# A change to a kernel

A Trainium2 kernel in Tile for eight cores. Each change is traced through the code before it is run; then its result is given, and at the end why.

## The inputs

From the reference program:

~~~python
D_MODEL = 2048
BATCH = 1
SEQ = 512
DEPTH = 2
CHUNK = 64
N_META = 16
D_A = D_MODEL // 2
CONV_WIDTH = 31
H_B = 8
DH_B = D_MODEL // (2 * H_B)
D_C = D_MODEL // 8
H_IDX = 16
D_IDX = 64
TOPK_MAX = 256
Q_BLOCK = 128
N_BUCKETS = 32
MAX_DISTANCE = 128
D_MIX_EVEN = D_A + H_B * DH_B
EVEN_SPLITS = (D_A, D_A, D_A, H_B * DH_B, D_C, H_B * DH_B, H_IDX * D_IDX, D_IDX, H_IDX)
P_EVEN = sum(EVEN_SPLITS)
H_C = 16
DK_C = D_MODEL // H_C
DV_C = D_MODEL // H_C
D_REC = H_C * DK_C
N_EVEN = (DEPTH + 1) // 2
N_ODD = DEPTH // 2
RMS_EPS = 1e-6
LN_EPS = 1e-5
NEG_INF = -1e30
kernel_name = 'chunk_causal_hybrid_conv_dsa_hgrn2'
_drawn_inputs = setup_float32
def setup_float32(seed: int = 0) -> dict:
    key = jax.random.key(0)
    ks = jax.random.split(key, 20)
    nrm = lambda k, shape, s: jax.random.normal(k, shape, jnp.float32) * s
    return {
        'x': nrm(ks[0], (BATCH, SEQ, D_MODEL), 1.0),
        'meta_tokens': nrm(ks[1], (N_META, D_MODEL), 1.0),
        'norm_gain': 1.0 + nrm(ks[2], (DEPTH, D_MODEL), 0.02),
        'final_norm_gain': 1.0 + nrm(ks[3], (D_MODEL,), 0.02),
        'rel_bias_table': nrm(ks[4], (N_BUCKETS, H_B), 0.5),
        'w_in_even': nrm(ks[5], (N_EVEN, D_MODEL, P_EVEN), D_MODEL ** -0.5),
        'conv_w': nrm(ks[6], (N_EVEN, CONV_WIDTH, D_A), CONV_WIDTH ** -0.5),
        'conv_b': nrm(ks[7], (N_EVEN, D_A), 0.01),
        'conv_ln_gain': 1.0 + nrm(ks[8], (N_EVEN, D_A), 0.02),
        'conv_ln_bias': nrm(ks[9], (N_EVEN, D_A), 0.01),
        'kv_norm_gain': 1.0 + nrm(ks[10], (N_EVEN, D_C), 0.02),
        'w_uk': nrm(ks[11], (N_EVEN, H_B, D_C, DH_B), D_C ** -0.5),
        'w_uv': nrm(ks[12], (N_EVEN, H_B, D_C, DH_B), D_C ** -0.5),
        'w_out_even': nrm(ks[13], (N_EVEN, D_MIX_EVEN, D_MODEL), D_MIX_EVEN ** -0.5),
        'w_in_odd': nrm(ks[14], (N_ODD, D_MODEL, 4 * D_REC), D_MODEL ** -0.5),
        'lb_logits': nrm(ks[15], (DEPTH, D_REC), 0.1),
        'rec_norm_gain': 1.0 + nrm(ks[16], (N_ODD, D_REC), 0.02),
        'w_out_odd': nrm(ks[17], (N_ODD, D_REC, D_MODEL), D_REC ** -0.5),
    }
def setup_float32(seed=0):
    import zlib
    import numpy as np
    out = dict(_drawn_inputs(seed))
    spreads = {}
    factors = {'norm_gain': 2.893,
     'final_norm_gain': 8.64,
     'conv_b': 8.0,
     'conv_ln_gain': 31.73,
     'conv_ln_bias': 58.231,
     'kv_norm_gain': 8.0,
     'lb_logits': 8.0,
     'rec_norm_gain': 25.773}
    for name, (base, spread) in spreads.items():
        noise = np.random.default_rng([zlib.crc32(name.encode()), seed]).standard_normal(out[name].shape)
        drawn = base * np.exp(spread * noise) if base else spread * noise
        out[name] = __import__('jax').numpy.asarray(drawn.astype(out[name].dtype))
    for name, factor in factors.items():
        out[name] = (out[name] * factor).astype(out[name].dtype)
    return out
def setup_inputs():
    return {k: jnp.asarray(v).astype(jnp.bfloat16) for k, v in setup_float32(0).items()}
~~~

## The kernel

This version passes the check below. Parts that the changes do not touch are left out, as marked.

~~~python
import math
import ml_dtypes
import numpy as np
import concourse.bass as bass
from concourse import mybir
BF = mybir.dt.bfloat16
F32 = mybir.dt.float32
ALU = mybir.AluOpType
ACT = mybir.ActivationFunctionType
AX = mybir.AxisListType
T = 528
D = 2048
# ... lines 13 to 43 left out
class _Consts:
# ... lines 45 to 48 left out
    def add(self, name, a):
# ... lines 50 to 56 left out
def _consts():
    b = _Consts()
    b.add("id", np.eye(128, dtype=np.float32))
    b.add("ones", np.ones((128, 128), np.float32))
    rel = np.arange(VLEN) - 527
    oh = (np.arange(32)[:, None] == _bucket(rel)[None, :]).astype(np.float32)
    b.add("onehot", oh)
# ... lines 64 to 66 left out
    b.add("causal", np.concatenate([caus[:, :264], caus[:, 264:]], 0))
# ... lines 68 to 72 left out
    b.add("sel0", np.concatenate([sel, 0 * sel], 0))
    b.add("sel1", np.concatenate([0 * sel, sel], 0))
    s = np.arange(128)[:, None]
    t = np.arange(128)[None, :]
    for L in (64, 32, 16):
        b.add(f"lv{L}", ((s // (2 * L) == t // (2 * L)) & (s % (2 * L) < L) & (t % (2 * L) >= L)).astype(np.float32))
    b.add("leaf", ((s // 16 == t // 16) & (s <= t)).astype(np.float32))
    f = _Consts()
    f.add("id", np.eye(128, dtype=np.float32))
    f.add("ones", np.ones((128, 128), np.float32))
# ... lines 83 to 86 left out
    f.add("selab", sa.reshape(66, 256))
# ... lines 88 to 92 left out
    f.add("fold", fold.reshape(128, 256))
    f.add("swap", np.roll(np.eye(128, dtype=np.float32), 64, axis=0))
    return b, f
def kernel(tc, ins, outs):
    nc = tc.nc
    G = [list(range(8))]
    pid = nc.partition_id()
    V, S, P, PE = nc.vector, nc.scalar, nc.gpsimd, nc.tensor
# ... lines 101 to 116 left out
    def gather(cc_pool_dst, src, pat):
        with tc.collective(replica_groups=G, shared_outs=[cc_pool_dst], sems=1) as cc:
            inc = cc.remote_dma_broadcast_einops(cc_pool_dst, src, remote_sem=cc.sems[0], repeat=pat)
            cc.wait_inc(cc.sems[0], inc, acquire=[cc_pool_dst])
    def a2a(dst, src):
        with tc.collective(replica_groups=G, shared_outs=[dst], sems=1) as cc:
            inc = cc.remote_dma_broadcast_einops(dst, src, remote_sem=cc.sems[0], rearrange="R p S f -> S p R f")
            cc.wait_inc(cc.sems[0], inc, acquire=[dst])
    per = tc.sbuf_pool(name="per", bufs=1)
    per_p = per.__enter__()
    ar_cm = tc.sbuf_pool(name="arena", bufs=1)
    ar = ar_cm.__enter__()
    def A(name, shape, dt, off):
        return ar.tile(shape, dt, name=name, offset=off)
    psw_cm = tc.psum_pool(name="psw", bufs=2)
    psw = psw_cm.__enter__()
    pso_cm = tc.psum_pool(name="pso", bufs=4)
    pso = pso_cm.__enter__()
    def wide():
        return psw.tile([128, 2, 512], F32, name="wide", tag="wide")
    def one():
        return pso.tile([128, 512], F32, name="one", tag="one")
    def oneb():
        return pso.tile([128, 1024], BF, name="oneb", tag="one")
    cbt = per_p.tile([128, cb.n], BF, name="cbt")
    cft = per_p.tile([128, cf.n], F32, name="cft")
    def B(name, rows=None, lo=0, hi=None):
        o, r, n = cb.at[name]
        return cbt[: (rows or r), o + lo : o + (n if hi is None else hi)]
    def F(name, rows=None, lo=0, hi=None):
        o, r, n = cf.at[name]
        return cft[: (rows or r), o + lo : o + (n if hi is None else hi)]
    mh = per_p.tile([128, 8], F32, name="mh")
    pv = per_p.tile([128, 64], F32, name="pv")
    wout1 = per_p.tile([128, 16, 256], BF, name="wout1")
    win2 = [None] * 4
    h = per_p.tile([128, 2, T], F32, name="h")
    rh1 = per_p.tile([128, T], F32, name="rh1")
    rs1 = per_p.tile([128, 8], F32, name="rs1")
    hg = [per_p.tile([128, 2, n], BF, name=f"hg{i}") for i, (_, n) in enumerate(HALF)]
    def rstd_cols(ss, n, scale, eps, pool, nm, eng=None):
        v = pool.tile([128, 8], F32, name=nm + "_v")
        r = pool.tile([128, 8], F32, name=nm + "_r")
        (eng or V).tensor_scalar(v[:, :n], ss, scale, eps, ALU.mult, ALU.add)
        P.tensor_tensor(r[:, :n], v[:, :n], mh[:, :n], ALU.pow)
        return r
    def diag_rows(o, r, rows, pool, nm):
        dg_ = pool.tile([128, 128], F32, name=f"{nm}_dg", bufs=2)
        V.tensor_scalar(dg_[:rows, :rows], F("id", rows, hi=rows), r, None, ALU.mult)
        PE.matmul(o, F("ones", rows), dg_[:rows, :rows], start=True, stop=True)
    def diag_all(o16, o512, r, off, nm):
        dd = A(f"{nm}_dd", [128, 5, 128], F32, off)
        V.tensor_tensor(
            dd[:], F("id").unsqueeze(1).to_broadcast([128, 5, 128]), r.unsqueeze(2).to_broadcast([128, 5, 128]), ALU.mult
        )
        PE.matmul(o512, F("ones"), dd[:, 1:5], start=True, stop=True)
        PE.matmul(o16, F("ones", 16), dd[:16, 0, :16], start=True, stop=True)
    man = tc.manual_schedule()
    man.__enter__()
    with tc.sbuf_pool(name="l0", bufs=1) as l0:
        warm = l0.tile([1, 8], F32, name="warm")
        sso = l0.tile([128, 8], F32, name="sso")
        ub = l0.tile([128, 30 + T], BF, name="ub")
        V.memset(warm[:], 0.0)
# ... lines 181 to 190 stand in the diff
        nc.scalar.dma_start(out=prow0[:], in_=g0[0].rearrange("(k p) -> k p", p=128))
# ... lines 192 to 198 stand in the diff
        prm("cb", ins["conv_b"][:, :], 1)
        prm("lng", ins["conv_ln_gain"][:, :], 1)
        prm("lnb", ins["conv_ln_bias"][:, :], 1)
        def pc(name, i=0):
            return pv[:, NP[name] + i : NP[name] + i + 1]
        xt = [A(f"xt{n}", [128, D], BF, 4096 * n) for n in range(4)]
        mt = A("mt", [16, D], BF, 20864)
        wqi = A("wqi", [128, 16, 128], BF, 41856)
# ... lines 207 to 217 left out
                dma(out=wqi[:], in_=w1v[:, :, bass.ds(pid * 128 + 5376, 128)])
        dma(out=mt[:], in_=meta[:, :])
        dma(out=wkw[:], in_=w1v[:, :, 6400:6480])
        dma(out=cft[:], in_=cf_dram[:])
        wm = A("wm", [128, 5, 16, 128], BF, 112256)
        def load_wm(si):
            base = (0, 1024, 3072, 4352, 2048)[si]
            dma(out=wm[:, si], in_=w1v[:, :, bass.ds(pid * 128 + base, 128)])
# ... lines 226 to 231 stand in the diff
        for half in range(2):
            pt = oneb()
            for k in range(8):
                PE.transpose(pt[:, 66 * k : 66 * k + 66], xo[:, 128 * (8 * half + k) : 128 * (8 * half + k) + 128], B("id", 66, hi=66))
            V.tensor_copy(xoT[:, 8 * half : 8 * half + 8].rearrange("p a b -> p (a b)"), pt[:, :528])
        rso = rstd_cols(sso[:, 0:1], 1, 1.0 / D, 1e-6, l0, "rso")
        xT = A("xT", [128, 16, T], BF, 62336)
        def xtrans(n):
            if n < 4:
                for half in range(2):
                    pt = oneb()
                    for k in range(8):
                        kk = 8 * half + k
                        PE.transpose(pt[:, 128 * k : 128 * k + 128], xt[n][:, 128 * kk : 128 * kk + 128], B("id"))
                    dst = xT[:, 8 * half : 8 * half + 8, 16 + 128 * n : 144 + 128 * n]
                    srcv = pt[:].rearrange("p (a b) -> p a b", b=128)
                    if half == 0:
                        S.copy(dst, srcv)
                    else:
                        V.tensor_copy(dst, srcv)
            else:
                pt = oneb()
                for k in range(16):
                    PE.transpose(pt[:, 16 * k : 16 * k + 16], mt[:, 128 * k : 128 * k + 128], B("id", 16, hi=16))
                V.tensor_copy(xT[:, :, 0:16], pt[:, :256].rearrange("p (a b) -> p a b", b=16))
        gb_ = pv[:, 0:16].unsqueeze(2)
        def hilo(src, n, nm, o1, o2):
            prod = A(nm + "_pr", [128, 16, n], F32, o1)
            hl = A(nm + "_hl", [128, 2, 16, n], BF, o2)
            gb = gb_.to_broadcast([128, 16, n])
            def hi(q):
                ks_ = slice(8 * q, 8 * q + 8)
                V.tensor_tensor(prod[:, ks_], src[:, ks_], gb[:, ks_], ALU.mult)
                S.copy(hl[:, 0, ks_], prod[:, ks_])
            def lo(q):
                ks_ = slice(8 * q, 8 * q + 8)
                V.tensor_tensor(hl[:, 1, ks_], prod[:, ks_], hl[:, 0, ks_], ALU.subtract)
# ... lines 269 to 285 stand in the diff
        load_wm(0)
        load_wm(1)
        prm("lb", ins["lb_logits"].rearrange("a (k p) -> (a k) p", p=128), 4, nc.sync)
# ... lines 289 to 295 stand in the diff
        xtrans(2)
        lo(0)
        lo(1)
        xtrans(3)
        xtrans(4)
        pq = one()
# ... lines 302 to 311 stand in the diff
            F("id", 66, hi=66).unsqueeze(1).to_broadcast([66, 8, 66]),
# ... lines 313 to 330 stand in the diff
        kw = l0.tile([66, 80], F32, name="kw")
        kw0 = l0.tile([66, 80], F32, name="kw0")
        kn = l0.tile([66, 64], F32, name="kn")
# ... lines 334 to 344 stand in the diff
        V.tensor_tensor(khl[:, 1], kn[:].unsqueeze(1).to_broadcast([66, 2, 64]), khl[:, 0], ALU.subtract)
# ... lines 346 to 364 stand in the diff
        wab = l0.tile([128, 8], F32, name="wab")
        V.tensor_scalar(wsg[:], pw[:, :8], 0.0, 2.0, ALU.is_ge, ALU.mult)
# ... lines 367 to 399 stand in the diff
        wc = A("wc", [128, 16, 256], BF, 104064)
        dma(out=wc[:], in_=w1v[:, :, 4096:4352])
        load_wm(2)
        wuk = l0.tile([128, 2, 128], BF, name="wuk")
        dma(out=wuk[:], in_=ins["w_uk"][0][0].rearrange("(a p) d -> p a d", p=128))
        load_wm(3)
        load_wm(4)
        wuv = l0.tile([128, 8, 2, 128], BF, name="wuv")
        for hh in range(8):
            dma(out=wuv[:, hh], in_=ins["w_uv"][0][hh].rearrange("(a p) d -> p a d", p=128))
        dma(out=wout1[:], in_=ins["w_out_even"][0].rearrange("(k p) n -> p k n", p=128))
        for si, off in ((1, 62336), (0, 70528), (2, 41856), (3, 50048)):
            win2[si] = A(f"win2{si}", [128, 16, 256], BF, off)
# ... lines 413 to 431 stand in the diff
        kv = kall[:].rearrange("p r (a j) -> p r a j", a=2)
        acc = [A(f"acc{i}", [128, T], F32, 8192 + 2112 * i) for i in range(2)]
        for p in range(8):
            sp = wide()
            for half in range(2):
                o = sp[:, half, :264]
                rs = slice(4 * half, 4 * half + 4)
                PE.matmul(o, qbd[:, p, 0], kv[:, rs, 0], start=True, stop=False)
                PE.matmul(o, qbd[:, p, 1], kv[:, rs, 0], start=False, stop=False)
                PE.matmul(o, qbd[:, p, 0], kv[:, rs, 1], start=False, stop=True)
            rl = A(f"rl{p}", [128, T], F32, 12416 + 2112 * (p % 2))
            S.activation(v2(rl[:]), sp[:, :, :264], ACT.Relu, scale=wab[:, p : p + 1])
            if p == 0:
# ... lines 445 to 458 stand in the diff
                sc[:, :264],
                F("fold", lo=128 * half, hi=128 * half + 128),
                acc[1][:, 264 * half : 264 * half + 264],
# ... lines 462 to 471 stand in the diff
            for it in range(lo, hi):
                a = work[it % 2] if it else score
                b_ = work[(it + 1) % 2]
                V.max(out=m8[:, 8 * it : 8 * it + 8], in_=a[:])
                if it < 15:
                    V.match_replace(out=b_[:], in_to_replace=m8[:, 8 * it : 8 * it + 8], in_values=a[:], imm_value=MARK)
        topk_rounds(0, 3)
        V.scalar_tensor_tensor(ub[:, 30:], th[:], 1.0, tv[:], ALU.add, ALU.mult)
# ... lines 480 to 486 left out
        P.memset(ssc[:], 1.0)
        S.activation(craw[:], pcl[:66, :256], ACT.Copy, scale=rso[:66, 0:1])
        S.activation(junk2[:, :256], craw[:], ACT.Square, accum_out=ssc[:66, 0:1])
        rsc = rstd_cols(ssc[:, 0:1], 1, 1.0 / 256, 1e-6, l0, "rsc", P)
        cn = l0.tile([66, 256], BF, name="cn")
        S.activation(cn[:], craw[:], ACT.Copy, scale=rsc[:66, 0:1])
        pb0, pb1 = one(), one()
        PE.matmul(pb0[:8, :512], tab[:], B("onehot", hi=512), start=True, stop=True)
        PE.matmul(pb1[:8, : VLEN - 512], tab[:], B("onehot", lo=512), start=True, stop=True)
        vt = l0.tile([8, VLEN], BF, name="vt")
        S.copy(vt[:, :512], pb0[:8, :512])
        S.copy(vt[:, 512:], pb1[:8, : VLEN - 512])
# ... lines 499 to 509 left out
        pcv = wide()
        def conv_half(half):
            for i in range(31):
                PE.matmul(pcv[:, half, :264], dg[:, i], ub[:, i + 264 * half : i + 264 * half + 264], start=(i == 0), stop=(i == 30))
        conv_half(0)
        pct = oneb()
        cmine = l0.tile([128, 132], BF, name="cmine")
        for a in range(2):
            PE.transpose(pct[:, 66 * a : 66 * a + 66], cn[:, 128 * a : 128 * a + 128], B("id", 66, hi=66))
        for a in range(2):
            S.activation(cmine[:, 66 * a : 66 * a + 66], pct[:, 66 * a : 66 * a + 66], ACT.Copy, scale=pc("kvg", a))
        call = l0.tile([128, 8, 132], BF, name="call")
        with tc.collective(replica_groups=G, shared_outs=[call[:]], sems=1) as cc:
            inc = cc.remote_dma_broadcast_einops(call[:], cmine[:], remote_sem=cc.sems[0], repeat="R p f -> S p R f")
            for b in range(4):
                P.tensor_copy(bias[b][:], bst[b][:, bass.ds(7 - pid, WB[b])])
            P.tensor_copy(biasm[:], bstm[:, bass.ds(7 - pid, 16)])
            cc.wait_inc(cc.sems[0], inc, acquire=[call[:]])
        cT = A("cT", [128, 2, T], BF, 8192)
        cv = call[:].rearrange("p r (a j) -> p a j r", a=2)
        for a in range(2):
            S.copy(cT[:, a].rearrange("p (j r) -> p j r", r=8), cv[:, a])
        conv_half(1)
        uc = l0.tile([128, T], BF, name="uc")
        uq = l0.tile([128, T], BF, name="uq")
        S.activation(v2(uc[:]), pcv[:, :, :264], ACT.Identity, bias=pc("cb"))
        S.activation(uq[:], uc[:], ACT.Square)
        pq_ = project(2, (0,))
        pst = one()
        stt = l0.tile([128, 10], F32, name="stt")
        P.memset(stt[:], 0.0)
        for n in range(5):
            rows, t0 = (16, 0) if n == 0 else (128, 16 + 128 * (n - 1))
            PE.matmul(pst[:rows, n : n + 1], uc[:, t0 : t0 + rows], B("ones", hi=1), start=True, stop=True)
            PE.matmul(pst[:rows, 5 + n : 6 + n], uq[:, t0 : t0 + rows], B("ones", hi=1), start=True, stop=True)
        S.copy(stt[:, 1:5], pst[:, 1:5])
        S.copy(stt[:, 6:10], pst[:, 6:10])
        S.copy(stt[:16, 0:1], pst[:16, 0:1])
        S.copy(stt[:16, 5:6], pst[:16, 5:6])
        sta = l0.tile([128, 8, 10], F32, name="sta")
        gather(sta[:], stt[:], "R p f -> S p R f")
        def norm_stats():
            sts = l0.tile([128, 10], F32, name="sts")
            V.tensor_reduce(sts[:], sta[:].rearrange("p r n -> p n r"), AX.X, ALU.add)
# ... lines 554 to 556 left out
            V.tensor_tensor(mu2[:], sts[:, 5:10], mu2[:], ALU.subtract)
            V.tensor_scalar(mu2[:], mu2[:], 0.0, None, ALU.max)
            return sts, rstd_cols(mu2[:], 5, 1.0, 1e-5, l0, "rln")
        lnx = l0.tile([128, T], F32, name="lnx", tag="tf32", bufs=2)
        lns = l0.tile([128, T], BF, name="lns")
        amine = l0.tile([128, T], BF, name="amine")
        aall = A("aall", [128, 8, T], BF, 79232)
        def norm_apply(sts, rln):
# ... lines 565 to 569 left out
            for t0, n_, pa_, pb_ in ((16, 512, pr2[:], pm2[:]), (0, 16, p16[:, :16], p16[:, 16:32])):
                tsl = slice(t0, t0 + n_)
                V.tensor_tensor(lnx[:, tsl], uc[:, tsl], pa_, ALU.mult)
                V.tensor_tensor(lnx[:, tsl], lnx[:, tsl], pb_, ALU.subtract)
            V.tensor_scalar(lnx[:], lnx[:], pc("lng"), pc("lnb"), ALU.mult, ALU.add)
            S.activation(lns[:], lnx[:], ACT.Tanh, scale=0.5)
            V.scalar_tensor_tensor(lns[:], lns[:], 1.0, lnx[:], ALU.add, ALU.mult)
        def amine_():
            V.scalar_tensor_tensor(amine[:], lns[:], 0.25, ga[:], ALU.mult, ALU.mult)
        nst = norm_stats()
        sw = one()
        PE.matmul(sw[:, :128], F("swap"), m8[:], start=True, stop=True)
        thr = l0.tile([128, 1], F32, name="thr")
        cand = l0.tile([128, 128], F32, name="cand")
        V.tensor_tensor(cand[:, 0:127], m8[:, 0:127], sw[:, 126::-1], ALU.min)
        V.tensor_tensor(cand[:, 127:128], m8[:, 127:128], sw[:, 127:128], ALU.max)
        V.tensor_reduce(thr[:], cand[:], AX.X, ALU.max)
        nm = l0.tile([128, 264], BF, name="nm")
# ... lines 588 to 594 stand in the diff
            PE.transpose(puk[:, 128 * a : 128 * a + 128], wuk[:, a], B("id"))
        wukT = l0.tile([128, 256], BF, name="wukT")
        S.activation(wukT[:], puk[:, :256], ACT.Copy, scale=128 ** -0.5)
        def to_send(dst, ps, fn):
            for half in range(2):
                S.activation(
                    dst[:, :, 33 * half : 33 * half + 33], ps[:, half, :264].rearrange("p (j r) -> p r j", r=8), fn
                )
        for a in range(2):
            pl = wide()
            for half in range(2):
                PE.matmul(
                    pl[:, half, :264], wukT[:, 128 * a : 128 * a + 128], qT[:, 264 * half : 264 * half + 264], start=True, stop=True
                )
            to_send(gsend[:, :, a], pl, ACT.Copy)
        qlat = A("qlat", [128, 8, 132], BF, 24032)
        a2a(qlat[:], gsend[:].rearrange("p a b c -> p a (b c)"))
        cs = A("cs", [128, 5, 256], BF, 10304)
        for n in range(5):
            rows = min(128, T - 128 * n)
            pt = oneb()
            for a in range(2):
                PE.transpose(pt[:rows, 128 * a : 128 * a + 128], cT[:, a, 128 * n : 128 * n + rows], B("id"))
            S.copy(cs[:rows, n], pt[:rows, :256])
        norm_apply(*nst)
        P.tensor_copy(win2[0][:, 0, 0:1], qlat[:, 0, 0:1])
# ... lines 621 to 627 stand in the diff
        load_win(3)
        wout2 = A("wout2", [128, 16, 256], BF, 30208)
        grv = qlat[:].rearrange("p h (a j) -> p h a j", a=2)
        qpk = A("qpk", [128, 2, 5, 128], BF, 38400)
        for a in range(2):
            V.tensor_copy(
                qpk[:, a, 0:4].rearrange("p b (h j) -> p b h j", h=8), grv[:, :, a, 2:66].rearrange("p h (b j) -> p b h j", b=4)
            )
            V.tensor_copy(qpk[:, a, 4, 0:16].rearrange("p (h j) -> p h j", h=8), grv[:, :, a, 0:2])
# ... lines 637 to 640 left out
        def att_qk(b, bank):
            rows, W, bs = geom(b)
            pieces = [(0, W)] if W <= 512 else [(0, 264), (264, 264)]
            for i, (s0, w) in enumerate(pieces):
# ... lines 645 to 647 left out
                PE.matmul(o, B("id", rows, hi=rows), bs[:rows, s0 : s0 + w], start=False, stop=(b < 0))
            pend[b] = (bank, pieces)
        def att_mask(b):
            rows, W, bs = geom(b)
            bank, pieces = pend[b]
            for i, (s0, w) in enumerate(pieces) if b >= 0 else ():
                for hf in range(2):
                    PE.matmul(
                        bank[:rows, i, :w].rearrange("p (j r) -> p j r", r=8)[:, :, 4 * hf : 4 * hf + 4],
                        B(f"sel{hf}", lo=128 * b, hi=128 * b + 128),
# ... lines 658 to 663 left out
            mx = l0.tile([128, 1], F32, name="mx", bufs=3)
            V.tensor_reduce(mx[:rows], lv, AX.XY, ALU.max, negate=True)
            pr = l0.tile([128, W], BF, name=f"pr{b}")
            sm = l0.tile([128, 1], F32, name="sm", bufs=5)
# ... lines 668 to 671 left out
        def att_scale(b):
            rows, W, pr, sm = pend[b]
            rr = l0.tile([128, 1], F32, name="rr", bufs=2)
            V.reciprocal(rr[:rows], sm[:rows])
            V.tensor_scalar(pr[:rows, :W], pr[:rows, :W], rr[:rows], None, ALU.mult)
        def att_t(b):
            rows, W, pr, sm = pend[b]
            ns = (W + 127) // 128
            pt = oneb()
            for n in range(ns):
                w = min(128, W - 128 * n)
                PE.transpose(pt[:w, 128 * n : 128 * n + rows], pr[:rows, 128 * n : 128 * n + w], B("id", rows, hi=rows))
            pT = l0.tile([128, 5, 128], BF, name="pT", bufs=5)
            if ns > 1:
                S.copy(pT[:, : ns - 1, :rows], pt[:, : 128 * (ns - 1)].rearrange("p (a b) -> p a b", b=128)[:, :, :rows])
# ... lines 687 to 717 left out
            V.tensor_tensor(
                bmine[i][:], pbo[:, : 8 * nj].rearrange("p (h j) -> p h j", h=8), gbr[:, :, j0 : j0 + nj], ALU.mult
            )
        def att_send(i):
            gather(ball[i][:], bmine[i][:].rearrange("p a b -> p (a b)"), "R p f -> S p R f")
        ga = l0.tile([128, T], BF, name="ga")
        tga = l0.tile([128, T], BF, name="tga")
        gate_o = [None]
# ... lines 726 to 734 stand in the diff
        att_qk(0, bw0[:, 0:1])
        att_qk(1, b1[:].unsqueeze(1))
        att_qk(2, b2[:].unsqueeze(1))
        att_qk(3, bw1[:])
        att_mask(-1)
        att_mask(0)
        att_mask(1)
        att_mask(2)
# ... lines 743 to 748 left out
        V.tensor_tensor(lbd[:], pv[:, NP["lb"] : NP["lb"] + 2], pv[:, NP["lb"] + 2 : NP["lb"] + 4], ALU.subtract)
        lbt = per_p.tile([128, 2], F32, name="lbt")
        S.activation(lbt[:], lbd[:], ACT.Tanh, scale=0.5)
# ... lines 752 to 754 left out
        V.tensor_scalar(fsc[:], lbt[:], 0.25, 0.25, ALU.mult, ALU.add)
        V.tensor_scalar(fbi[:], fsc[:], -1.0, 1.0, ALU.mult, ALU.add)
        V.tensor_scalar(fmn[:], fsc[:], 1.0, 2.4e-7, ALU.mult, ALU.add)
# ... lines 758 to 764 left out
        with tc.collective(replica_groups=G, shared_outs=[aall[:], ball[0][:]], sems=2) as cc:
            i0 = cc.remote_dma_broadcast_einops(aall[:], amine[:], remote_sem=cc.sems[0], repeat="R p f -> S p R f")
            i1 = cc.remote_dma_broadcast_einops(
                ball[0][:], bmine[0][:].rearrange("p a b -> p (a b)"), remote_sem=cc.sems[1], repeat="R p f -> S p R f"
            )
            cc.wait_inc(cc.sems[0], i0, acquire=[aall[:]])
            cc.wait_inc(cc.sems[1], i1, acquire=[ball[0][:]])
# ... lines 772 to 775 left out
        hsum = A("hsum", [128, 2, T], BF, 100800)
# ... lines 777 to 782 left out
        def y_mm(i, part):
            t0, n = HALF[i]
            if part == 0:
                pys[i] = wide()
# ... lines 787 to 795 left out
        def y_post(i):
            t0, n = HALF[i]
            for a in range(2):
                V.tensor_tensor(h[:, a, t0 : t0 + n], pys[i][:, a, :n], h[:, a, t0 : t0 + n], ALU.add)
                S.activation(hg[i][:, a], h[:, a, t0 : t0 + n], ACT.Copy, scale=pc("g1", a))
            for a in range(2):
                S.activation(hsum[:, a, t0 : t0 + n], h[:, a, t0 : t0 + n], ACT.Square)
        def y_stats(i):
            pss = one()
            for q, (c0, w) in enumerate(((0, 16), (16, 128), (144, 128)) if i == 0 else ((272, 128), (400, 128))):
                for a in range(2):
                    PE.matmul(pss[:w, q : q + 1], hsum[:, a, c0 : c0 + w], B("ones", hi=1), start=(a == 0), stop=(a == 1))
# ... lines 808 to 812 left out
        def y_send(i, between):
            with tc.collective(replica_groups=G, shared_outs=[hallp[i][:], hsa[i][:]], sems=2) as cc:
                i1 = cc.remote_dma_broadcast_einops(hallp[i][:], hg[i][:], remote_sem=cc.sems[1], repeat="R p a f -> S p R a f")
                between()
                i0 = cc.remote_dma_broadcast_einops(hsa[i][:], hst[i][:], remote_sem=cc.sems[0], repeat="R p f -> S p R f")
                cc.wait_inc(cc.sems[1], i1, acquire=[hallp[i][:]])
                cc.wait_inc(cc.sems[0], i0, acquire=[hsa[i][:]])
        def y_rstd(i):
# ... lines 821 to 823 left out
            V.tensor_reduce(hsr[:], hsa[i][:].rearrange("p r n -> p n r"), AX.X, ALU.add)
            hsv = per_p.tile([128, n], F32, name=f"hsv{i}")
            V.tensor_scalar(hsv[:], hsr[:], 1.0 / D, 1e-6, ALU.mult, ALU.add)
            P.tensor_tensor(rs1[:, c0 : c0 + n], hsv[:], mh[:, :n], ALU.pow)
# ... lines 828 to 837 left out
    with tc.sbuf_pool(name="l1", bufs=1) as l1:
# ... lines 839 to 859 left out
        def prev_(i):
            lo = 15 if i == 0 else 0
            return bcs[i][:, :, lo : lo + 256].rearrange("p h (c l) -> p h c l", l=128)[:, :, :, 0:1]
# ... lines 863 to 866 left out
        def seg(i, si, hd, o):
            n = LT[i]
            for k in range(16):
                PE.matmul(
                    o[:, hd], win2[si][:, k, 128 * hd : 128 * hd + 128], hallp[i][:, k // 2, k % 2], start=(k == 0), stop=(k == 15)
                )
        def seg_tile(i):
            return wide()[:, :, : LT[i]]
        def rows(i):
# ... lines 876 to 878 left out
            V.tensor_tensor(
                dd[:],
                F("id").unsqueeze(1).to_broadcast([128, m, 128]),
# ... lines 882 to 885 left out
            PE.matmul(pa[:, 0:256], F("ones"), dd[:, m - 2 : m], start=True, stop=True)
            t0 = HALF[i][0]
            if i == 0:
                PE.matmul(pa[:, 256:272], F("ones", 16), dd[:16, 0, :16], start=True, stop=True)
                S.activation(rh1[:, 0:16], pa[:, 256:272], ACT.Copy, scale=0.5)
                t0 = 16
            S.activation(rh1[:, t0 : t0 + 256], pa[:, 0:256], ACT.Copy, scale=0.5)
        def scale_tokens(i, o):
            t0, n = HALF[i]
            z = l1.tile([128, 2, n], F32, name=f"z{i}", tag="z", bufs=4)
            V.tensor_tensor(z[:], o, rh1[:, t0 : t0 + n].unsqueeze(1).to_broadcast([128, 2, n]), ALU.mult)
            return z
        def tanh_of(i, z):
            th_ = l1.tile([128, 2, LT[i]], BF, name=f"th{i}", tag="th", bufs=3)
            S.activation(th_[:], z[:], ACT.Tanh)
            return th_
        def silu_q(i, z, th_):
            V.scalar_tensor_tensor(qqs[i][:], th_[:], 1.0, z[:], ALU.add, ALU.mult)
        def silu_g(i, z, th_):
            V.scalar_tensor_tensor(ggs[i][:], th_[:], 1.0, z[:], ALU.add, ALU.mult)
        def forget(i, z):
            n = LT[i]
            S.activation(z[:], z[:], ACT.Tanh)
            for hd in range(2):
                V.tensor_scalar(z[:, hd], z[:, hd], fsc[:, hd : hd + 1], fbi[:, hd : hd + 1], ALU.mult, ALU.add)
            P.tensor_scalar(kks[i][:], z[:], -1.0, 1.0, ALU.mult, ALU.add)
# ... lines 912 to 914 left out
        def running(i, lf):
            if i == 1:
                V.tensor_copy(bcs[1][:, :, 0:1], bcs[0][:, :, 271:272])
            for hd in range(2):
                o = bcs[i][:, hd] if i == 0 else bcs[i][:, hd, 1:257]
                V.tensor_tensor_scan(
                    o, lf[:, hd], lf[:, hd], 0.0 if i == 0 else bcs[1][:, hd, 0:1], ALU.add, ALU.bypass
                )
        def seg_v(c):
# ... lines 924 to 930 left out
            S.activation(vvs[c][:rows_], pvv[:rows_, :256], ACT.Copy, scale=rs1[:rows_, c : c + 1])
        fac = [dict(), dict()]
        def dtile(i):
            return l1.tile([128, 2, N], F32, name=f"dl{i}", tag="dl", bufs=4)
        def etile(i, nm):
            return l1.tile([128, 2, N], BF, name=f"{nm}{i}", tag="e", bufs=7)
        def level_exp(i, L, eng):
# ... lines 938 to 941 left out
            eng.tensor_tensor(dv[:, :, :, :L], ref, bl[:, :, :, :L], ALU.subtract)
            eng.tensor_tensor(dv[:, :, :, L:], bl[:, :, :, L:], ref, ALU.subtract)
# ... lines 944 to 953 left out
        def leaf_exp(i):
            d = dtile(i)
            bl = b_(i).rearrange("p h (n l) -> p h n l", l=16)
            V.tensor_tensor(
# ... lines 958 to 960 left out
                ALU.subtract,
# ... lines 962 to 965 left out
            S.activation(e2[:], d[:], ACT.Exp, scale=-1.0)
# ... lines 967 to 973 left out
        def carry_exp(i, eng):
# ... lines 975 to 978 left out
            eng.tensor_tensor(
                d[:].rearrange("p h (c l) -> p h c l", l=128), bl, prev_(i).to_broadcast([128, 2, 2, 128]), ALU.subtract
# ... lines 981 to 984 left out
            eng.tensor_tensor(
# ... lines 986 to 988 left out
                ALU.subtract,
# ... lines 990 to 993 left out
            eng.tensor_tensor(dd_[:].unsqueeze(3)[:, :, :nk], last[:, :, :nk], prev_(i)[:, :, :nk], ALU.subtract)
# ... lines 995 to 997 left out
            if i == 0:
                dm = l1.tile([128, 2, 16], F32, name="dm")
                eng.tensor_tensor(dm[:], bcs[0][:, :, 15:16].to_broadcast([128, 2, 16]), bcs[0][:, :, 0:16], ALU.subtract)
# ... lines 1001 to 1016 left out
        def state_keys(i):
            nk = (2, 1)[i]
            kst = fac[i]["kst"]
            pkt_ = oneb()
            for hd in range(2):
                for c in range(nk):
                    PE.transpose(
                        pkt_[:, 256 * hd + 128 * c : 256 * hd + 128 * c + 128], kst[:, hd, 128 * c : 128 * c + 128], B("id")
                    )
            if i == 0:
                for hd in range(2):
                    PE.transpose(pkt_[:16, 512 + 128 * hd : 640 + 128 * hd], kmt[:, hd], B("id"))
                S.copy(kms[:], pkt_[:16, 512:768])
            ks = pt_("ks", i)
            S.copy(ks[:, :, : 128 * nk], pkt_[:, :512].rearrange("p (a b) -> p a b", a=2)[:, :, : 128 * nk])
# ... lines 1032 to 1034 left out
        def states(i):
# ... lines 1036 to 1049 left out
            for c in cs_:
                new = l1.tile([128, 256], F32, name="state", bufs=2)
                if c == 0:
                    V.tensor_copy(new[:], pus[c])
                else:
                    for hd in range(2):
                        hs_ = slice(128 * hd, 128 * hd + 128)
                        o = (c - 1) % 2
                        V.scalar_tensor_tensor(
                            new[:, hs_], cur_[0][:, hs_], dec[:, hd, o : o + 1], pus[c][:, hs_], ALU.mult, ALU.add
                        )
                s_b = l1.tile([128, 256], BF, name=f"s_b{c}")
                S.copy(s_b[:], new[:])
# ... lines 1063 to 1066 left out
        def scores(i):
            for nm_, key in LV:
# ... lines 1069 to 1076 left out
                V.tensor_tensor(
                    am[:].rearrange("p (c t) -> p c t", c=4),
                    pa[:].rearrange("p (c t) -> p c t", c=4),
                    B(nm_).unsqueeze(1).to_broadcast([128, 4, 128]),
# ... lines 1081 to 1084 left out
        def values(i):
            pos[i] = po, pss_ = one(), one()
            for hd in range(2):
# ... lines 1088 to 1094 left out
                o2 = l1.tile([128, 256], BF, name="o2", bufs=2)
                S.activation(o2[:], po[:, 256 * hd : 256 * hd + 256], ACT.Square)
                for ci in range(2):
                    PE.matmul(
                        pss_[:, 2 * hd + ci : 2 * hd + ci + 1],
                        o2[:, 128 * ci : 128 * ci + 128],
                        B("ones", hi=1),
# ... lines 1102 to 1104 left out
        def rms(i, between=lambda: None):
# ... lines 1106 to 1108 left out
            V.tensor_scalar(rv[:], pss_[:, :4], 1.0 / 128, 1e-6, ALU.mult, ALU.add)
            P.tensor_tensor(ro[:], rv[:], mh[:, :4], ALU.pow)
            V.tensor_tensor(
                rdd[i][:],
                F("id").unsqueeze(1).to_broadcast([128, 4, 128]),
# ... lines 1114 to 1116 left out
            on = l1.tile([128, 2, 256], F32, name="on")
            for hd in range(2):
                V.scalar_tensor_tensor(
                    on[:, hd],
                    ggs[i][:, hd, X0[i] : X0[i] + 256],
                    pc("rg", hd),
# ... lines 1123 to 1128 left out
            PE.matmul(pr_[:], F("ones"), rdd[i][:], start=True, stop=True)
# ... lines 1130 to 1134 left out
        def y2(i, parts=(0, 1)):
            ov = oall[i][:].rearrange("p r (a t) -> p r a t", a=2)
            t0 = 16 + 256 * i
            for a in parts:
# ... lines 1139 to 1143 left out
                V.tensor_tensor(h2s[i][:, a], py[:, :256], h[:, a, t0 : t0 + 256], ALU.add)
                S.activation(zfs[i][:, a], h2s[i][:, a], ACT.Copy, scale=pc("gf", a))
                S.activation(sq2[i][:, a], h2s[i][:, a], ACT.Square)
        def y2_rows(i):
            pt = oneb()
            for q in range(2):
                for a in range(2):
                    PE.transpose(
                        pt[:, 256 * q + 128 * a : 256 * q + 128 * a + 128], zfs[i][:, a, 128 * q : 128 * q + 128], B("id")
                    )
            S.copy(fins[i][:].rearrange("p a b -> p (a b)"), pt[:, :512])
            ps = one()
            for q in range(2):
                for a in range(2):
                    PE.matmul(
                        ps[:, q : q + 1], sq2[i][:, a, 128 * q : 128 * q + 128], B("ones", hi=1), start=(a == 0), stop=(a == 1)
                    )
            V.tensor_copy(st4[i][:], ps[:, :2])
        def o_send(cc, sem, i):
            return cc.remote_dma_broadcast_einops(
                oall[i][:], osend[i][:].rearrange("p a b -> p (a b)"), remote_sem=sem, repeat="R p f -> S p R f"
            )
        def fin_send(cc, sems, i):
            return (
                cc.remote_dma_broadcast_einops(st4a[i][:], st4[i][:], remote_sem=sems[0], repeat="R p f -> S p R f"),
                cc.remote_dma_broadcast_einops(
                    falls[i][:], fins[i][:].rearrange("p a b -> p (a b)"), remote_sem=sems[1], repeat="R p f -> S p R f"
                ),
            )
        def final(i):
            s4 = l1.tile([128, 2], F32, name=f"s4{i}")
            V.tensor_reduce(s4[:], st4a[i][:].rearrange("p r n -> p n r"), AX.X, ALU.add)
# ... lines 1176 to 1190 left out
        P.tensor_copy(wout2[:, 0, 0:1], hsa[1][:, 0, 0:1])
# ... lines 1192 to 1194 left out
        level_exp(0, 64, P)
# ... lines 1196 to 1203 left out
        level_exp(0, 32, P)
        level_exp(0, 16, P)
# ... lines 1206 to 1221 left out
        level_exp(1, 64, P)
        level_exp(1, 32, P)
# ... lines 1224 to 1232 left out
        level_exp(1, 16, P)
        gather(oall[0][:], osend[0][:].rearrange("p a b -> p (a b)"), "R p f -> S p R f")
# ... lines 1235 to 1258 left out
        with tc.collective(replica_groups=G, shared_outs=[st4a[0][:], falls[0][:], oall[1][:]], sems=3) as cc:
# ... lines 1260 to 1263 left out
            cc.wait_inc(cc.sems[2], i2, acquire=[oall[1][:]])
            cc.wait_inc(cc.sems[0], i0, acquire=[st4a[0][:]])
            cc.wait_inc(cc.sems[1], i1, acquire=[falls[0][:]])
# ... lines 1267 to 1269 left out
        with tc.collective(replica_groups=G, shared_outs=[st4a[1][:], falls[1][:]], sems=2) as cc:
            i0, i1 = fin_send(cc, cc.sems[0:2], 1)
            cc.wait_inc(cc.sems[0], i0, acquire=[st4a[1][:]])
            cc.wait_inc(cc.sems[1], i1, acquire=[falls[1][:]])
# ... lines 1274 to 1280 left out
~~~

## The check

Each version is built for the chip and then run in the instruction-level simulator with its race detector on. The run must end, and the outputs must be finite and agree with the reference within bounds. A version can fail by a data race, a semaphore race, a deadlock, NaN or inf, wrong values, a read of memory that it has not written, or a refusal by the build. The simulator fills memory that was never written with NaN and refuses most reads of bytes that still belong to an earlier tile. Tile gives a tile its slot at its first write; tiles of one tag take their slots in the order in which the code first writes them, while other ready work may be reordered; a deadlock over slots is found when the kernel is built.

## Change 1, to the kernel above

~~~diff
--- before.py
+++ after.py
@@ -181,10 +181,12 @@
         V.memset(sso[:], 1.0)
         V.memset(ub[:, 0:30], 0.0)
         P.memset(mh[:], -0.5)
+        qbd = A("qbd", [128, 8, 2, 128], BF, 4096)
         S.activation(warm[:], warm[:], ACT.Silu)
         dma(out=cbt[:, 0:256], in_=cb_dram[:, 0:256])
         prow0 = l0.tile([16, 128], BF, name="prow0")
-        prow = l0.tile([64, 128], BF, name="prow")
+        prow = l0.tile([36, 128], BF, name="prow")
+        prow2 = l0.tile([10, 128], BF, name="prow2")
         NP = {"g0": 0}
         cur = [0]
         g0 = ins["norm_gain"]
@@ -192,7 +194,10 @@
         xo = A("xo", [66, D], BF, 16640)
         def prm(name, ap, rows, eng=nc.gpsimd):
             NP[name] = 16 + cur[0]
-            eng.dma_start(out=prow[cur[0] : cur[0] + rows], in_=ap)
+            if cur[0] < 36:
+                eng.dma_start(out=prow[cur[0] : cur[0] + rows], in_=ap)
+            else:
+                eng.dma_start(out=prow2[cur[0] - 36 : cur[0] - 36 + rows], in_=ap)
             cur[0] += rows
         prm("cw", ins["conv_w"][0], 31)
         prm("kvg", ins["kv_norm_gain"][0].rearrange("(k p) -> k p", p=128), 2)
@@ -226,6 +231,11 @@
         pp0 = oneb()
         PE.transpose(pp0[:, :16], prow0[:], B("id", 16, hi=16))
         V.tensor_copy(pv[:, :16], pp0[:, :16])
+        pp = oneb()
+        PE.transpose(pp[:, :36], prow[:], B("id", 36, hi=36))
+        cwh = l0.tile([128, 31], F32, name="cwh")
+        V.tensor_copy(pv[:, 16:52], pp[:, :36])
+        V.tensor_scalar(cwh[:], pv[:, NP["cw"] : NP["cw"] + 31], 0.5, None, ALU.mult)
         xoT = l0.tile([128, 16, 66], BF, name="xoT")
         junk = A("junk", [128, D], BF, 24960)
         S.activation(junk[:66], xo[:], ACT.Square, accum_out=sso[:66, 0:1])
@@ -269,17 +279,15 @@
             return hl, hi, lo
         rrall = l0.tile([128, 8], F32, name="rrall")
         dg = A("cdiag", [128, 31, 128], BF, 96128)
-        cwh = l0.tile([128, 31], F32, name="cwh")
         def taps(lo, hi):
             for i in range(lo, hi):
                 P.tensor_scalar(dg[:, i], B("id"), cwh[:, i : i + 1], 1.0, ALU.mult, ALU.mult)
         xtrans(0)
         xtrans(1)
-        qbd = A("qbd", [128, 8, 2, 128], BF, 4096)
-        P.memset(qbd[:], 0.0)
         xog = l0.tile([128, 16, 66], BF, name="xog")
         with tc.collective(replica_groups=G, shared_outs=[rrall[:]], sems=1) as cc:
             inc = cc.remote_dma_broadcast_einops(rrall[:], rso[:, 0:1], remote_sem=cc.sems[0], repeat="R p f -> S p (R f)")
+            taps(0, 14)
             P.tensor_tensor(xog[:], xoT[:], gb_.to_broadcast([128, 16, 66]), ALU.mult)
             cc.wait_inc(cc.sems[0], inc, acquire=[rrall[:]])
         P.tensor_copy(wm[:, 0, 0, 0:1], rrall[:, 0:1])
@@ -289,7 +297,6 @@
         prm("rg", ins["rec_norm_gain"][0].rearrange("(k p) -> k p", p=128), 2, nc.sync)
         prm("gf", ins["final_norm_gain"].rearrange("(k p) -> k p", p=128), 2, nc.sync)
         prm("g1", g0[1].rearrange("(r k p) -> r k p", r=8, p=128)[bass.ds(pid, 1)].rearrange("a k p -> (a k) p"), 2, nc.sync)
-        npar = cur[0]
         wqi_hl, hi, lo = hilo(wqi, 128, "wqi", 45952, 54144)
         hi(0)
         hi(1)
@@ -302,10 +309,24 @@
         def qi_mm(hl, k0, k1):
             for k in range(k0, k1):
                 PE.matmul(pq[:], wqi_hl[:, hl, k], xT[:, k, 16:T], start=(hl == 0 and k == 0), stop=(hl == 1 and k == 15))
-        qi_mm(0, 0, 12)
+        xn = A("xn", [128, 16, T], BF, 79232)
+        def norm(k0, k1):
+            for k in range(k0, k1):
+                V.tensor_scalar(xn[:, k], xT[:, k], pc("g0", k), None, ALU.mult)
+        qi_mm(0, 0, 16)
         wkw_hl, hi, lo = hilo(wkw, 80, "wkw", 31616, 36736)
         hi(0)
         hi(1)
+        norm(0, 8)
+        lo(0)
+        lo(1)
+        qi_mm(1, 0, 16)
+        taps(14, 31)
+        norm(8, 16)
+        qsend = A("qsend", [128, 8, 2, 64], BF, 0)
+        pqv = pq[:].rearrange("p (j r) -> p r j", r=8)
+        S.copy(qsend[:, :, 0], pqv)
+        V.tensor_tensor(qsend[:, :, 1], pqv, qsend[:, :, 0], ALU.subtract)
         drr = A("drr", [66, 8, 66], F32, 25088)
         V.tensor_tensor(
             drr[:],
@@ -313,18 +334,6 @@
             rrall[:66].unsqueeze(2).to_broadcast([66, 8, 66]),
             ALU.mult,
         )
-        rh0 = l0.tile([128, T], F32, name="rh0")
-        pr0 = wide()
-        for half in range(2):
-            PE.matmul(pr0[:, half, :264], F("ones", 66), drr[:, 4 * half : 4 * half + 4], start=True, stop=True)
-        for half in range(2):
-            S.copy(
-                rh0[:].rearrange("p (j r) -> p r j", r=8)[:, 4 * half : 4 * half + 4],
-                pr0[:, half, :264].rearrange("p (r j) -> p r j", r=4),
-            )
-        lo(0)
-        lo(1)
-        qi_mm(0, 12, 16)
         pk = one()
         for k in range(16):
             PE.matmul(pk[:66, :160], xoT[:, k], wkw_hl[:, :, k], start=(k == 0), stop=(k == 15))
@@ -334,11 +343,6 @@
         khl = l0.tile([66, 2, 2, 64], BF, name="khl")
         kmine = l0.tile([128, 132], BF, name="kmine")
         S.copy(kw0[:], pk[:66, 0:80])
-        xn = A("xn", [128, 16, T], BF, 79232)
-        def norm(k):
-            V.scalar_tensor_tensor(xn[:, k], xT[:, k], pc("g0", k), rh0[:], ALU.mult, ALU.mult)
-        norm(0)
-        norm(1)
         V.tensor_tensor(kw[:], pk[:66, 80:160], kw0[:], ALU.add)
         V.tensor_scalar(kn[:], kw[:, :64], rso[:66, 0:1], None, ALU.mult)
         V.tensor_copy(khl[:, 0], kn[:].unsqueeze(1).to_broadcast([66, 2, 64]))
@@ -346,19 +350,45 @@
         wv = kw[:, 64:80].rearrange("p (a b) -> p a b", b=2)
         wev = l0.tile([66, 2, 8], F32, name="wev")
         V.tensor_copy(wev[:], wv.rearrange("p a b -> p b a"))
-        norm(2)
-        qi_mm(1, 0, 10)
+        qrecv = A("qrecv", [128, 8, 128], BF, 2048)
+        with tc.collective(replica_groups=G, shared_outs=[qrecv[:]], sems=1) as cc:
+            inc = cc.remote_dma_broadcast_einops(
+                qrecv[:], qsend[:].rearrange("p a b c -> p a (b c)"), remote_sem=cc.sems[0], rearrange="R p S f -> S p R f"
+            )
+            cc.wait_inc(cc.sems[0], inc, acquire=[qrecv[:]])
+        def project(si, halves=(0, 1), o=None):
+            o = o or wide()
+            for half in halves:
+                for k in range(16):
+                    PE.matmul(
+                        o[:, half, :264], wm[:, si, k], xn[:, k, 264 * half : 264 * half + 264], start=(k == 0), stop=(k == 15)
+                    )
+            return o
+        def v2(ap):
+            return ap.rearrange("p (a b) -> p a b", a=2)
+        def scaled(dst, o):
+            V.tensor_tensor(v2(dst), o[:, :, :264], v2(rh0[:]), ALU.mult)
+        rh0 = l0.tile([128, T], F32, name="rh0")
+        pr0 = wide()
+        for half in range(2):
+            PE.matmul(pr0[:, half, :264], F("ones", 66), drr[:, 4 * half : 4 * half + 4], start=True, stop=True)
+        for half in range(2):
+            S.copy(
+                rh0[:].rearrange("p (j r) -> p r j", r=8)[:, 4 * half : 4 * half + 4],
+                pr0[:, half, :264].rearrange("p (r j) -> p r j", r=4),
+            )
+        tv = l0.tile([128, T], F32, name="tv", tag="tf32", bufs=2)
+        pgv = project(0, (0,))
         pw = one()
         for a in range(2):
             PE.matmul(pw[:, :8], F("selab", lo=128 * a, hi=128 * a + 128), wev[:, a], start=(a == 0), stop=(a == 1))
         pkt = oneb()
         for a in range(2):
             PE.transpose(pkt[:, 66 * a : 66 * a + 66], khl[:, a].rearrange("p a b -> p (a b)"), B("id", 66, hi=66))
-        qi_mm(1, 10, 16)
-        pp = oneb()
-        PE.transpose(pp[:, :npar], prow[:npar], B("id", npar, hi=npar))
-        V.tensor_copy(pv[:, 16 : 16 + npar], pp[:, :npar])
-        V.tensor_scalar(cwh[:], pv[:, NP["cw"] : NP["cw"] + 31], 0.5, None, ALU.mult)
+        project(0, (1,), pgv)
+        pp2 = oneb()
+        PE.transpose(pp2[:, :10], prow2[:], B("id", 10, hi=10))
+        V.tensor_copy(pv[:, 52:62], pp2[:, :10])
         V.tensor_copy(kmine[:], pkt[:, :132])
         kall = l0.tile([128, 8, 132], BF, name="kall")
         wsg = l0.tile([128, 8], F32, name="wsg")
@@ -367,33 +397,11 @@
         V.tensor_scalar(wsg[:], wsg[:], -1.0, None, ALU.add)
         V.tensor_tensor(wab[:], pw[:, :8], wsg[:], ALU.mult)
         S.copy(h[:], xT[:, bass.ds(pid * 2, 2)])
-        def xrow(k):
-            t_ = A(f"xr{k}", [128, T], F32, 96128 if k == 12 else 104064 + 2112 * (k - 13))
-            P.tensor_tensor(t_[:], xT[:, k], rh0[:], ALU.mult)
-            S.activation(xn[:, k], t_[:], ACT.Copy, scale=pc("g0", k))
-        xrow(13)
-        xrow(14)
-        xrow(15)
         with tc.collective(replica_groups=G, shared_outs=[kall[:]], sems=1) as cc:
             inc = cc.remote_dma_broadcast_einops(kall[:], kmine[:], remote_sem=cc.sems[0], repeat="R p f -> S p R f")
-            xrow(12)
             cc.wait_inc(cc.sems[0], inc, acquire=[kall[:]])
-        for k in range(3, 7):
-            norm(k)
-        qsend = A("qsend", [128, 8, 2, 64], BF, 0)
-        pqv = pq[:].rearrange("p (j r) -> p r j", r=8)
-        S.copy(qsend[:, :, 0], pqv)
-        V.tensor_tensor(qsend[:, :, 1], pqv, qsend[:, :, 0], ALU.subtract)
-        qrecv = A("qrecv", [128, 8, 128], BF, 2048)
-        with tc.collective(replica_groups=G, shared_outs=[qrecv[:]], sems=1) as cc:
-            inc = cc.remote_dma_broadcast_einops(
-                qrecv[:], qsend[:].rearrange("p a b c -> p a (b c)"), remote_sem=cc.sems[0], rearrange="R p S f -> S p R f"
-            )
-            cc.wait_inc(cc.sems[0], inc, acquire=[qrecv[:]])
-        for k in range(7, 12):
-            norm(k)
-        P.tensor_copy(cbt[:, 256:257], qrecv[:, 0, 0:1])
-        taps(0, 31)
+        P.tensor_copy(cbt[:, 256:257], kall[:, 0, 0:1])
+        scaled(tv[:], pgv)
         dma(out=cbt[:, 256:], in_=cb_dram[:, 256:])
         tab = l0.tile([32, 8], BF, name="tab")
         dma(out=tab[:], in_=ins["rel_bias_table"][:, :])
@@ -413,19 +421,7 @@
         def load_win(si):
             dma(out=win2[si][:], in_=wiv[:, :, bass.ds(pid * 256 + 2048 * si, 256)])
         load_win(1)
-        def project(si, halves=(0, 1), o=None):
-            o = o or wide()
-            for half in halves:
-                for k in range(16):
-                    PE.matmul(
-                        o[:, half, :264], wm[:, si, k], xn[:, k, 264 * half : 264 * half + 264], start=(k == 0), stop=(k == 15)
-                    )
-            return o
-        def v2(ap):
-            return ap.rearrange("p (a b) -> p a b", a=2)
-        tv = l0.tile([128, T], F32, name="tv", tag="tf32", bufs=2)
-        pgv = project(0)
-        S.copy(v2(tv[:]), pgv[:, :, :264])
+        th = l0.tile([128, T], F32, name="th", tag="tf32", bufs=2)
         qrv = qrecv[:].rearrange("p a (b c) -> p a b c", c=64)
         V.tensor_copy(qbd[0:64, :, :, 0:64], qrv[0:64])
         V.tensor_copy(qbd[64:128, :, :, 64:128], qrv[64:128])
@@ -445,14 +441,7 @@
                 V.tensor_scalar(acc[0][:], rl[:], wsg[:, 0:1], None, ALU.mult)
             else:
                 V.scalar_tensor_tensor(acc[p % 2][:], rl[:], wsg[:, p : p + 1], acc[(p + 1) % 2][:], ALU.mult, ALU.add)
-        th = l0.tile([128, T], F32, name="th", tag="tf32", bufs=2)
-        pgg = wide()
-        def gate_mm(half):
-            for k in range(16):
-                PE.matmul(
-                    pgg[:, half, :264], wm[:, 1, k], xn[:, k, 264 * half : 264 * half + 264], start=(k == 0), stop=(k == 15)
-                )
-        gate_mm(0)
+        pgg = project(1)
         sc = one()
         for half in range(2):
             PE.matmul(
@@ -462,10 +451,10 @@
                 start=(half == 0),
                 stop=(half == 1),
             )
-        gate_mm(1)
-        S.activation(v2(th[:]), pgg[:, :, :264], ACT.Tanh, scale=0.5)
         score = A("score", [128, 264], F32, 16640)
         work = [A(f"work{i}", [128, 264], F32, 17696 + 1056 * i) for i in range(2)]
+        scaled(th[:], pgg)
+        S.activation(th[:], th[:], ACT.Tanh, scale=0.5)
         V.scalar_tensor_tensor(score[:], B("causal"), NEG, sc[:, :264], ALU.mult, ALU.add)
         m8 = l0.tile([128, 128], F32, name="m8")
         def topk_rounds(lo, hi):
@@ -588,7 +577,7 @@
         V.scalar_tensor_tensor(nm[:], score[:], thr[:], B("causal"), ALU.is_lt, ALU.max)
         qT = l0.tile([128, T], BF, name="qT")
         project(2, (1,), pq_)
-        S.copy(v2(qT[:]), pq_[:, :, :264])
+        scaled(qT[:], pq_)
         gsend = A("gsend", [128, 8, 2, 66], BF, 20864)
         puk = oneb()
         for a in range(2):
@@ -621,7 +610,9 @@
         load_win(0)
         load_win(2)
         gbs = A("gbs", [128, 8, 66], BF, 22976)
-        to_send(gbs[:], project(3), ACT.Silu)
+        gbz = l0.tile([128, T], F32, name="gbz", tag="tf32", bufs=2)
+        scaled(gbz[:], project(3))
+        to_send(gbs[:], v2(gbz[:]), ACT.Silu)
         gbr = A("gbr", [128, 8, 66], BF, 26144)
         a2a(gbr[:], gbs[:])
         P.tensor_copy(win2[3][:, 0, 0:1], gbr[:, 0, 0:1])
@@ -726,9 +717,10 @@
         def gate_a():
             gate_o[0] = project(4)
         def gate_post():
-            o = gate_o[0][:, :, :264]
-            S.activation(v2(tga[:]), o, ACT.Tanh, scale=0.5)
-            V.scalar_tensor_tensor(v2(ga[:]), v2(tga[:]), 1.0, o, ALU.add, ALU.mult)
+            gaz = l0.tile([128, T], F32, name="gaz", tag="tf32", bufs=2)
+            scaled(gaz[:], gate_o[0])
+            S.activation(tga[:], gaz[:], ACT.Tanh, scale=0.5)
+            V.scalar_tensor_tensor(ga[:], tga[:], 1.0, gaz[:], ALU.add, ALU.mult)
         bw0, bw1 = wide(), wide()
         b1, b2 = one(), one()
         att_qk(-1, bw0[:, 1:2])
~~~

### Trace

1. The hunks, in order.
   - Hunk 1 declares `qbd` early (arena 4096, 8·2·128·2 = 4096 bytes) and splits the parameter rows into `prow` [36,128] and `prow2` [10,128].
   - Hunk 2: `prm` picks its tile by `cur[0] < 36`.
   - Hunk 3: the `prow` transpose, `pv[:, 16:52]` and `cwh` move ahead of `xoT`, using one slot of tag "one".
   - Hunk 4 removes the later `cwh` and `qbd` declarations and the line `P.memset(qbd[:], 0.0)`, and adds `taps(0, 14)` inside the `rrall` collective.
   - Hunk 5 removes `npar`.
   - Hunk 6: `xn` at 79232 is written by `norm(k0, k1)` without `rh0`; `qi_mm` runs whole; `taps(14, 31)` and `qsend` move up.
   - Hunks 7 and 8 move `rh0`/`pr0` and drop the old `norm`.
   - Hunk 9: the `qrecv` exchange moves up; `project`, `v2`, `scaled`, `tv`, `pgv` and `pp2` appear here.
   - Hunk 10 drops `xrow` and the old exchange, and adds `scaled(tv[:], pgv)`.
   - Hunk 11 removes the old `project`/`tv` and moves `th`.
   - Hunks 12 and 13: `pgg = project(1)`, then `scaled(th...)`.
   - Hunks 14 to 16: `qT`, `gbz` and `gaz` go through `scaled`; the last two join tag "tf32", bufs=2.

2. Parameter rows: does 36 match the rows loaded before the early transpose? `cw` 31, `kvg` 2, `cb` 1, `lng` 1 and `lnb` 1 give 36, and all five are issued above `pp = oneb()`. The remaining calls are `lb` 4, `rg` 2, `gf` 2 and `g1` 2. At `lb`, `cur[0]` is 36, so rows 0..3 of `prow2` are written; the last call, `g1`, has `cur[0]` = 44 and writes rows 8..9. `NP["lb"]` = 52 and `pv[:, 52:62]` holds ten columns. Both transposes have even bf16 widths (36 and 10), so the paired 2-byte PSUM writes land on whole words. The row count agrees everywhere.

3. `cwh` before `taps`: is it written first? `V.tensor_scalar(cwh[:], pv[:, NP["cw"] : NP["cw"] + 31], ...)` reads columns 16..46, written one line earlier by `V.tensor_copy(pv[:, 16:52], ...)`. Tile tracks that dependency. `dg` covers 96128 to 96128 + 31·256 = 104064; `xn` ends at 79232 + 16896 = 96128. The two abut without overlap, and `wc` begins at 104064.

4. The `hi`/`lo` rebinding: the `wqi` pair is fully used (`lo(0)`, `lo(1)` before `xtrans(3)`) before `wkw_hl, hi, lo = hilo(wkw, ...)`. The later `lo(0)`, `lo(1)` belong to `wkw` and come before the `pk` loop. `qi_mm(0, 0, 16)` starts at hl=0, k=0, and `qi_mm(1, 0, 16)` stops at hl=1, k=15: one accumulation group in the bank of `pq`. That group is still sound.

5. `qbd`: who writes its 4096 bytes per partition now? The removed line was `P.memset(qbd[:], 0.0)`. Hunk 1 adds only the declaration, followed at once by `S.activation(warm[:], warm[:], ACT.Silu)`; the memsets around it cover `warm`, `sso`, `ub` and `mh`. A declaration writes nothing and takes no slot. An unseen line is no candidate either: the omitted lines are unchanged, and those between the new and the old place of the declaration came before the name existed in the passing code.

6. The remaining writes are `V.tensor_copy(qbd[0:64, :, :, 0:64], qrv[0:64])` and `V.tensor_copy(qbd[64:128, :, :, 64:128], qrv[64:128])`. For p = 0, partitions 0..63 get columns 0..63 and partitions 64..127 get columns 64..127. The blocks [0:64, 64:128] and [64:128, 0:64] get no write; p = 4 and p = 7 are alike, for both values of index 2. Half of the tile is never written under the name `qbd`.

7. Are those blocks read? `PE.matmul(o, qbd[:, p, 0], kv[:, rs, 0], start=True, stop=False)` takes all 128 partitions and all 128 columns as the stationary operand. The Trainium skill's TensorE page says a matmul is `lhsT.T @ rhs` with the contraction over partitions, so for output row 0 the terms of partitions 64..127 enter through the unwritten block. The zeros were needed to make the operand block diagonal. The first trip, p = 0, half = 0, already makes the read.

8. What lies in those bytes? `xt1` is `A("xt1", [128, D], BF, 4096)`, bytes 4096..8191, exactly the range of `qbd`, on all 128 partitions. It is written by its load and read by `xtrans(1)`. The gaps therefore still hold `xt1`'s bytes. The simulator refuses this read of bytes that belong to an earlier tile, so the first `sp` matmul is refused. Finite stale values would have spoiled the score only if that check were absent.

9. Could something earlier stop the build or run? Tag "tf32", bufs=2, is first written in the order `tv`, `th`, `lnx`, `gbz`, `gaz`. `lnx` needs the slot of `tv`, last read at `V.scalar_tensor_tensor(ub[:, 30:], ...)`; `gbz` needs that of `th`, read by the same line; `gaz` needs that of `lnx`, last read in `norm_apply`. All of these reads precede the writes in the code, so no slot cycle arises.

10. PSUM "wide", bufs=2: `pr0` is drained by two `S.copy`, and `pgv` by `scaled(tv[:], pgv)` before the p loop takes further slots; `pgg` follows the loop. In tag "one", `pq` is drained by the `qsend` copies before `pk`, then `pw`, `pkt` and `pp2` follow. At most four are live.

11. `scaled` reads one PSUM tensor `o` and one SBUF tensor `rh0`, both [128,2,264], which respects the limit of one PSUM tensor input for VectorE in the skill's PSUM page. `rh0` is written before its first use in `scaled(tv[:], pgv)`. `qsend` (0..2047) and `qrecv` (2048..4095) lie in `xt0`, whose reader `xtrans(0)` comes earlier.

12. Algebra: `rh0` varies per token (a column of `xn`), so applying it after the projection equals applying it before, up to rounding. Projections 0 to 4 all pass through `scaled`. The values would agree apart from `qbd`.

13. Weighing: the one fault found is the lost zero fill of `qbd`, certain on every schedule, since no instruction writes the off-diagonal blocks. It should be met at the first indexer score matmul, as a read of bytes that still hold `xt1`. Wrong values would be second, were the read allowed. The forecast is a refused read.

Verdict before the run: it reads memory that it has not written, or goes out of bounds (chance of passing: 3 in 100).

### Result

The version read memory that it had not written, or went out of bounds.

~~~text
concourse.bass_interp.WorkerFailure: Worker process crashed during simulation: 1 (exit code 1), 2 (exit code 1), 3 (exit code 1), 4 (exit code 1), 5 (exit code 1), 6 (exit code 1), 7 (exit code 1), 8 (exit code 1)
Worker 1 raised RuntimeError: Attempt to read data for sbuf tensor qbd_135 (id: 19) accessed memory that's potentially conflicting with
- xt1_149 (line 130, id: 25)
(The other workers' errors are in this exception's `raised`, and on stderr.)
~~~

## Trying a fix

Steps 5 to 8 found this fault. The message pairs `qbd_135` with `xt1_149`: the bytes from arena offset 4096 that no write of `qbd` covers. A repair must supply zeros after `xtrans(1)`; beside the early declaration, the load of `xt1` would overwrite them.

~~~diff
--- before.py
+++ after.py
@@ -285,4 +285,5 @@
         xtrans(0)
         xtrans(1)
+        P.memset(qbd[:], 0.0)
         xog = l0.tile([128, 16, 66], BF, name="xog")
         with tc.collective(replica_groups=G, shared_outs=[rrall[:]], sems=1) as cc:
~~~

The memset covers all 4096 bytes per partition, waits for the last read of `xt1`, and comes before the two diagonal copies, so the operand is block diagonal again. It adds no tile and no space. The risk is a fault that the crash hid, in the early taps, the moved exchange or the later scaling by `rh0`; the slot and offset counts of the printed code show none, so a pass is likely. Chance of passing: 88 in 100.

The patched version passed the check.

The pass confirms that the missing zero fill was the fault and that nothing else in change 1 fails the check; the patched version was not run on a chip. The patch cures the fault and keeps all of change 1 except the removal of the memset, which again waits in Pool's work for the reads of `xt1`. It could also stand inside the `rrall` collective, next to `taps(0, 14)`. One sentence before the patch is wrong: beside the early declaration, the zeros would not be overwritten by the load of `xt1`. Tile keeps the first writes of overlapping tiles in program order, so that load would wait for the last use of `qbd`, which itself depends on `xt1` through `xT`, `pq` and `qrecv`: a deadlock. The place after `xtrans(1)` is right all the same.

## Why change 1 failed

The deciding rule is the simulator's: most reads of bytes that still belong to an earlier tile are refused, a matmul operand's among them. That the unwritten blocks of `qbd` are read comes from the code. The message names no instruction, so the first `sp` matmul is the likely one. Before the change, the memset after `xtrans(1)` took over all the bytes and zeroed them.

A chip would be harmed: a matmul sums over partitions, so leftovers of `xt1` would enter the scores, finite and wrong, and nothing in the printed code would report it. This is inferred from the code and was not run.

The trace in hindsight. The forecast was right, and by the true cause. Steps 5 to 8 decided it, and they hold.

Step 8's "written by its load" rests on left-out lines; the message's naming of `xt1` supports it.

The patched version keeps the rest of change 1, the early declaration included. In the check, build included, that settles the doubts of step 9 (slots of "tf32"), step 10 (PSUM slots), steps 2 and 3 (`prow2`, `cwh`) and step 12 (late scaling by `rh0`). No second fault was named.

To carry over. When a change moves or drops a write of a tile that reuses an earlier tile's bytes, compare the blocks still written with the blocks that are read. Where the reads need a zero fill, it must run after the earlier tile's last read.
